# A change to a kernel

A Trainium2 kernel in raw Bass. Each change is traced through the code before it is run; then its result is given, and at the end why.

## The inputs

From the reference program:

~~~python
D_MODEL = 1024
BATCH = 1
SEQ = 256
DEPTH = 2
D_FF = 2816
NORM_EPS = 1e-6
LRU_WIDTH = 512
LRU_HEADS = 8
LRU_HEAD_DIM = LRU_WIDTH // LRU_HEADS
LRU_CONV_WIDTH = 4
LRU_C = 8.0
MLA_HEADS = 8
QK_NOPE_DIM = 64
QK_ROPE_DIM = 32
V_HEAD_DIM = 64
Q_LORA_RANK = 384
KV_LORA_RANK = 256
ROPE_THETA = 10000.0
Q_BLOCK = 128
CONV_CH = 512
CONV_WIDTH = 31
N_BRANCH = 3
IN_A = 2 * LRU_WIDTH
IN_B = Q_LORA_RANK + KV_LORA_RANK + QK_ROPE_DIM
IN_C = 2 * CONV_CH
IN_G = N_BRANCH * D_MODEL
D_IN = IN_A + IN_B + IN_C + IN_G
MAX_POS_OFFSET = 4096
HEAD_DIM = 64
FOX_HEADS = 4
NSA_HEADS = 8
NSA_KV_GROUPS = 2
DIL_HEADS = 4
MIX_WIDTH = (FOX_HEADS + NSA_HEADS + DIL_HEADS) * HEAD_DIM
DIL_PATTERNS = ((128, 1), (512, 4), (2048, 16))
ROPE_THETA_2 = 500000.0
ROPE_DIM = HEAD_DIM // 4
CMP_BLOCK = 32
CMP_STRIDE = 16
CMP_HIDDEN = 4 * HEAD_DIM
SEL_BLOCK = 64
SEL_TOPK = 16
NSA_WINDOW = 512
CONV_WIDTH_2 = 3
RMS_EPS = 1e-6
NEG_INF = -1e30
FORCE_SCORE = 1e9
N_IN = sum(IN_SPLITS)
def setup_inputs(seed=0):
    out = dict(first_inputs(seed))
    for name, value in second_inputs(seed + 1).items():
        if name != "x":
            out[name + "_2"] = value
    return out
def setup_inputs(seed=0):
    import zlib
    import numpy as np
    out = dict(_drawn_inputs(seed))
    spreads = {}
    factors = {'ffn1_norm': 3.328,
     'lru_b_gate': 32.303,
     'q_norm': 8.0,
     'kv_norm': 5.043,
     'conv_ln_g': 2.842,
     'ffn2_norm': 3.959,
     'b_nsa_gate_2': 8.0,
     'cmp_pos_k_2': 4.987,
     'conv_b_2': 4.937,
     'conv_ln_b': 5.925,
     'conv_b_out': 3.657}
    for name, (base, spread) in spreads.items():
        noise = np.random.default_rng([zlib.crc32(name.encode()), seed]).standard_normal(out[name].shape)
        drawn = base * np.exp(spread * noise) if base else spread * noise
        out[name] = __import__('jax').numpy.asarray(drawn.astype(out[name].dtype))
    for name, factor in factors.items():
        out[name] = (out[name] * factor).astype(out[name].dtype)
    return out
~~~

## The kernel

This version passes the check below. Parts that the changes do not touch are left out, as marked.

~~~python
import concourse.bass as bass
from concourse import mybir
from contextlib import ExitStack
import numpy as np
F32 = mybir.dt.float32
F32R = mybir.dt.float32r
I32 = mybir.dt.int32
ACT = mybir.ActivationFunctionType
ALU = mybir.AluOpType
AX = mybir.AxisListType
T = 256
P = 128
D = 1024
KT = D // P
DEPTH = 2
FF = 2816
FT = FF // P
# ... lines 18 to 20 left out
SPLIT_SLOTS = 4
AHEAD = 3
FFN_AHEAD = 4
# ... lines 24 to 27 left out
RAW_UNITS2 = 3
LOG_EXP = "natural_log_exp_and_others"
# ... lines 30 to 48 left out
    at, out = 0, {}
# ... lines 50 to 92 left out
        self.freed_until, main, last, self.before = {"a": 0, "v": 0}, 0, {}, {}
# ... lines 94 to 126 left out
        self.marks, self.last = marks, last
class Signal:
    def __init__(self, sem, per, ahead=0):
        self.sem, self.per, self.ahead = sem, per, ahead
# ... lines 131 to 138 left out
    last = {("lr", 0): ("li", 1), ("uq", 0): ("uq", 1), ("uq", 2): ("uq", 3), ("uk", 0): ("uv", 1)}
# ... lines 140 to 153 left out
VB_COLS = 288
# ... lines 155 to 193 left out
FFN2_AT = len(UNIT_ORDER2)
# ... lines 195 to 208 left out
ALL_UNITS = UNITS1 * DEPTH + UNITS2 * DEPTH
LAYER1_AT = [l * len(UNITS1) for l in range(DEPTH)]
LAYER2_AT = [DEPTH * len(UNITS1) + l * len(UNITS2) for l in range(DEPTH)]
def build(nc, io):
    with ExitStack() as ctx:
        def sbuf(name, shape, dt=F32, stack=ctx):
            return stack.enter_context(nc.sbuf_tensor(name, shape, dt))
        raw = sbuf("raw", [P, RAW_SLOTS, 16 * P])
        w_hi = sbuf("w_hi", [P, SPLIT_SLOTS, 16 * P], F32R)
        w_lo = sbuf("w_lo", [P, SPLIT_SLOTS, 16 * P], F32R)
        x = sbuf("x", [P, KT, T])
        h_hi = sbuf("h_hi", [P, KT, T], F32R)
        h_lo = sbuf("h_lo", [P, KT, T], F32R)
# ... lines 222 to 226 left out
        std = sbuf("std", [P, T])
        rinv = sbuf("rinv", [P, T + 2])
        trig1 = sbuf("trig1", [P, T])
        cos2 = sbuf("cos2", [P, T])
        sin2 = sbuf("sin2", [P, T])
# ... lines 232 to 309 left out
        banks = [ctx.enter_context(nc.psum_tensor(f"bank{b}", [P, 512], F32)) for b in range(8)]
# ... lines 311 to 320 left out
        class Work:
            def __init__(self, tag, steps, *rules):
                self.g = Groups(steps, *rules)
                self.done_sem = signal(f"group_done_{tag}", self.g.marks, ahead=1)
# ... lines 325 to 328 left out
            def done(self, layer, group, more=0):
                return self.done_sem(layer, self.g.mark[group] + more)
# ... lines 331 to 337 left out
            def wait_banks_free(self, pe, layer, groups, taken=()):
# ... lines 339 to 351 left out
            def taken(self, layer, group, more=0):
                who, n = self.g.freer[group]
                return self.freed[who](layer, n + more)
        work1 = Work("1", layer_steps1())
# ... lines 356 to 358 left out
        turned = signal("turned")
        pos_in = signal("pos_in")
        turned2 = signal("turned2")
        trig_ready = signal("trig_ready")
# ... lines 363 to 373 left out
        n1 = Norms("1", 3, 3)
# ... lines 375 to 419 left out
        work2 = Work("2", layer_steps2(), FREER2, FIXED_BANK2)
        stream = Stream(ALL_UNITS, [(work1, l, mark) for l in range(DEPTH) for mark in used_marks1(work1.g.mark)]
                        + [(work2, l, mark) for l in range(DEPTH) for mark in used_marks2(work2.g.mark)])
        n2 = Norms("2", 4, 2)
        consts2_in = signal("consts2_in")
        trig2_ready = signal("trig2_ready")
# ... lines 426 to 457 left out
        def load_unit(sp, s, src, more=0):
            n = stream.units[s] * P
            if s >= RAW_SLOTS:
                sp.wait_ge(stream.lo_ready.sem, more + (s - RAW_SLOTS + 1))
            sp.dma_start(raw[:, s % RAW_SLOTS, 0:n], src).then_inc(stream.raw_full[s % RAW_SLOTS].sem, 16)
        def split_hi(act, s, more=0, half=0):
            n, before = stream.units[s] * P, s - SPLIT_SLOTS
            act.wait_ge(stream.raw_full[s % RAW_SLOTS].sem, half * 16 + 16 * (s // RAW_SLOTS + 1))
            if before >= 0:
                work, l, mark = stream.used[before]
                act.wait_ge(*work.done_sem(l, more + mark))
            act.activation(w_hi[:, s % SPLIT_SLOTS, 0:n], raw[:, s % RAW_SLOTS, 0:n], ACT.Copy).then_inc(stream.hi_ready.sem, 1)
        def split_lo(dve, s, more=0):
            n = stream.units[s] * P
            dve.wait_ge(stream.hi_ready.sem, more + (s + 1))
            dve.tensor_tensor(w_lo[:, s % SPLIT_SLOTS, 0:n], raw[:, s % RAW_SLOTS, 0:n],
                              w_hi[:, s % SPLIT_SLOTS, 0:n].bitcast(F32), ALU.subtract).then_inc(stream.lo_ready.sem, 1)
        def weights_ready(pe, s, more=0):
            pe.wait_ge(stream.lo_ready.sem, more + (s + 1))
        class Splitter:
            def __init__(self, one, units):
                self.one, self.next, self.units = one, 0, units
            def until(self, s):
                while self.next <= min(s, self.units - 1):
                    self.one(self.next)
                    self.next += 1
        def product(pe, out, s, block, x_hi, x_lo, start, stop, skip=False):
            hi = w_hi[:, s % SPLIT_SLOTS, block * P:block * P + P]
            lo = w_lo[:, s % SPLIT_SLOTS, block * P:block * P + P]
            pe.matmul(out, hi, x_hi, start=start, stop=False, skip_group_check=skip)
            pe.matmul(out, hi, x_lo, start=False, stop=False, skip_group_check=skip)
            return pe.matmul(out, lo, x_hi, start=False, stop=stop, skip_group_check=skip)
        def first_products(pe, nm, work, l, m, groups, stat):
            outs = [(work.out(g)[:, half * T:half * T + T], s, half) for g, s in groups for half in range(2)]
            for k in range(KT):
                pe.wait_ge(*nm.h_hi_ready(l, KT * m + k + 1))
                for out, s, half in outs:
                    at = slice((half * KT + k) * P, (half * KT + k + 1) * P)
                    pe.matmul(out, w_hi[:, s % SPLIT_SLOTS, at], h_hi[:, k], start=k == 0 and half == 0, stop=False,
                              skip_group_check=half == 1)
                    pe.matmul(out, w_lo[:, s % SPLIT_SLOTS, at], h_hi[:, k], start=False, stop=False, skip_group_check=half == 1)
            stat()
            for n, (out, s, half) in enumerate(outs):
                for k in range(KT):
                    if n == 0:
                        pe.wait_ge(*nm.h_ready(l, KT * m + k + 1))
                    at = slice((half * KT + k) * P, (half * KT + k + 1) * P)
                    last = pe.matmul(out, w_hi[:, s % SPLIT_SLOTS, at], h_lo[:, k], start=False, stop=k == KT - 1,
                                     skip_group_check=half == 1)
                if half:
                    last.then_inc(work.done_sem.sem, 1)
        def by_tiles(pe, work, l, groups, tile_ready, tile_used=None, stat_after=None, stat=None):
            outs = [(work.out(g)[:, half * T:half * T + T], s, half) for g, s in groups for half in range(2)]
            for k in range(KT):
                pe.wait_ge(*tile_ready(k))
                for n, (out, s, half) in enumerate(outs):
                    at = slice((half * KT + k) * P, (half * KT + k + 1) * P)
                    skip = half == 1
                    pe.matmul(out, w_hi[:, s % SPLIT_SLOTS, at], h_hi[:, k], start=k == 0 and half == 0, stop=False, skip_group_check=skip)
                    pe.matmul(out, w_hi[:, s % SPLIT_SLOTS, at], h_lo[:, k], start=False, stop=False, skip_group_check=skip)
                    last = pe.matmul(out, w_lo[:, s % SPLIT_SLOTS, at], h_hi[:, k], start=False, stop=k == KT - 1, skip_group_check=skip)
                    if k == KT - 1 and half:
                        last.then_inc(work.done_sem.sem, 1)
                if tile_used is not None and k < KT - 1:
# ... lines 522 to 524 left out
        def tokens_product(pe, out, s, at, width, x_hi, x_lo, start, stop):
            hi = w_hi[:, s % SPLIT_SLOTS, at:at + width]
            lo = w_lo[:, s % SPLIT_SLOTS, at:at + width]
# ... lines 528 to 530 left out
        def norm_pe(pe, work, nm, l, n, tokens=False):
            pe.wait_ge(*nm.sq_summed(l, KT * n + KT))
            pe.wait_ge(*work.bank_free(l, ("stat", n)))
            bank = work.out(("stat", n))
            last_sq = sq[:, (KT - 1) % 2]
            pe.matmul(bank[:, 0:T], ones, acc[:], start=True, stop=False)
            pe.wait_ge(*nm.sq_ready(l, KT * n + KT))
            last = pe.matmul(bank[:, 0:T], ones, last_sq, start=False, stop=True)
            if tokens:
                for q in range(2):
# ... lines 541 to 548 stand in the diff
            act.activation(into[:, 0:width], into[:, 0:width], ACT.Exp, scale=-0.5).then_inc(nm.std_ready.sem, 1)
        def gain1(l, n, t):
            return const[:, bass.ds(t + (CONST["gain1"] + KT * (3 * l + n)), 1)]
        def gain2(l, m, t):
            return const[:, bass.ds(t + (CONST["gain2"] + KT * (2 * l + m)), 1)]
        def raw_high(act, nm, t, gain):
            act.activation(h_hi[:, t], x[:, t], ACT.Identity, scale=gain).then_inc(nm.h_hi_ready.sem, 1)
        def raw_low(dve, nm, l, m, t, gain):
            dve.wait_ge(*nm.h_hi_ready(l, t + (KT * m + 1)))
            dve.scalar_tensor_tensor(h_lo[:, t], x[:, t], gain, h_hi[:, t].bitcast(F32), ALU.mult,
                                     ALU.subtract).then_inc(nm.h_ready.sem, 1)
        def scale_x(pool, nm, l, std_at):
# ... lines 561 to 568 stand in the diff
        def true_low(dve, nm, l, gain):
            for t in range(KT):
                dve.wait_ge(*nm.true_hi_ready(l, t + 1))
                dve.scalar_tensor_tensor(h_lo[:, t], scr[:, t], gain(t), h_hi[:, t].bitcast(F32), ALU.mult,
                                         ALU.subtract).then_inc(nm.true_ready.sem, 1)
        def square(act, nm, l, k, src, parity):
            act.wait_ge(*nm.sq_summed(l, k - 2))
            act.activation(sq[:, parity], src, ACT.Square).then_inc(nm.sq_ready.sem, 1)
        def sum_squares(pool, nm, l, first_k):
            pool.drain()
            pool.wait_ge(*nm.sq_ready(l, first_k + 1))
            pool.tensor_tensor(acc[:], sq[:, 0], sq[:, 1], ALU.add).then_inc(nm.sq_summed.sem, 2)
            for t in range(2, KT - 1):
                pool.drain()
                pool.wait_ge(*nm.sq_ready(l, first_k + t))
                pool.tensor_tensor(acc[:], acc[:], sq[:, t % 2], ALU.add).then_inc(nm.sq_summed.sem, 2 if t == KT - 2 else 1)
        def by_r(n):
            return rinv[:, 0:T].unsqueeze(1).to_broadcast([P, n, T])
        def halves(ap):
            return ap.rearrange("p (a t) -> p a t", t=T)
        def ffn_pe(pe, work, nm, l, w, at, n, m, hidden, raw_units):
            up, down = f"up{w}", f"down{w}"
            def up_unit(j, more):
                s = at + j
                weights_ready(pe, s, more)
                out = banks[j % 4]
                for half in range(2):
                    for k in range(KT):
# ... lines 597 to 604 stand in the diff
                norm_pe(pe, work, nm, l, n)
                weights_ready(pe, at + 2)
                by_tiles(pe, work, l, [((up, 2), at + 2)], raw_ready, nm.raw_used)
                weights_ready(pe, at + 3)
                by_tiles(pe, work, l, [((up, 3), at + 3)], lambda k: nm.true_ready(l, k + 1))
                with pe.Fori(0, 4) as it:
                    for u in range(4):
                        pe.wait_ge(*work.taken(l, (up, 0), it * 4 + u))
                        up_unit(4 + u, it * 4)
                for j in range(20, FT):
# ... lines 615 to 621 stand in the diff
                        up_unit(2 + u, it * 4)
# ... lines 623 to 629 stand in the diff
                        weights_ready(pe, s, it * 4)
                        pe.wait_ge(*hidden(l, w * FT + (half + 1) * HALF - 3 * half))
                        for b in range(HALF):
                            k = half * HALF + b
                            if k >= FT - 3:
                                pe.wait_ge(*hidden(l, w * FT + k + 1))
                            last = product(pe, banks[2 + g][:, 0:T], s, b, hid_hi[:, k], hid_lo[:, k],
                                           k == 0, k == FT - 1)
                        last.then_inc(work.done_sem.sem, 1)
        def ffn_act(act, l, w, at, then, split):
            up, down, work = f"up{w}", f"down{w}", work1
            def gated(j, more, parity, split_next):
                act.wait_ge(*work.taken(l, (up, 0), more + j))
                act.activation(scaled[:, parity, 0:T], scaled[:, parity, 0:T], ACT.Silu).then_inc(silu_ready.sem, 1)
                split_next()
                act.wait_ge(*hid_made(l, more + (w * FT + j + 1)))
                act.activation(hid_hi[:, more + j], hid[:, parity], ACT.Copy).then_inc(hid_hi_ready.sem, 1)
            with act.Fori(0, 4) as it:
                for u in range(4):
                    gated(u, it * 4, u % 2, lambda: split_hi(act, at + u + FFN_AHEAD, it * 4, it * 2))
# ... lines 650 to 655 stand in the diff
                act.wait_ge(*work.taken(l, (down, 0), more + t))
                square(act, n1, l2, more + (KT * n2_ + t + 1), x[:, more + t], t % 2)
                raw_high(act, n1, more + t, gain1(l2, n2_, more + t))
            with act.Fori(0, 3) as it:
                for g in range(2):
                    split_hi(act, base + 2 * g, it * 4, it * 2)
# ... lines 662 to 671 stand in the diff
                bank = banks[j % 4]
                dve.wait_ge(*work.done(l, (up, 0), more + j))
                dve.tensor_tensor(halves(scaled[:, parity]), halves(bank[:, :]), by_r(2),
                                  ALU.mult).then_inc(work.freed["v"].sem, 1)
                if before:
                    low_part(j - 1, more)
                dve.wait_ge(*silu_ready(l, more + (w * FT + j + 1)))
# ... lines 679 to 685 left out
            dve.wait_ge(*n1.std_ready(l, n + 1))
            for j in range(2):
                gated(j, 0, j % 2, lambda: split.until(at + j + FFN_AHEAD), j > 0)
            with dve.Fori(0, 4) as it:
                for u in range(2, 6):
                    gated(u, it * 4, u % 2, lambda: split_lo(dve, at + u + FFN_AHEAD, it * 4))
            split.next = at + 18 + FFN_AHEAD
            for j in range(18, FT):
                gated(j, 0, j % 2, lambda: split.until(at + j + FFN_AHEAD))
            low_part(FT - 1, 0)
            base = at + FT + FFN_AHEAD
            l2, n2_ = then
            def residual(t, more):
                dve.wait_ge(*work.done(l, (down, 0), more * 2 + 2 * t))
                dve.scalar_tensor_tensor(x[:, more + t], banks[2 + t % 2][:, 0:T], 0.5, x[:, more + t], ALU.mult,
                                         ALU.add).then_inc(work.freed["v"].sem, 1)
            with dve.Fori(0, 3) as it:
                for g in range(2):
                    split_lo(dve, base + 2 * g, it * 4)
                    residual(g, it * 2)
# ... lines 706 to 716 stand in the diff
            with sp.Fori(0, (count - skip) // 2) as it:
                for u in range(skip, skip + 2):
                    load_unit(sp, at + u, src[it * 2 + u], it * 2)
        def scores_pe(pe, work, l, g, q, k):
            pe.wait_ge(*work.bank_free(l, g))
            out = work.out(g)
            pe.matmul(out[:, 0:P], q[:, 0:P], k[:, 0:P], start=True, stop=True)
            pe.matmul(out[:, P:3 * P], q[:, P:2 * P], k[:, 0:2 * P], start=True, stop=True).then_inc(work.done_sem.sem, 1)
        def transpose_pe(pe, work, l, g, ready, probs, parity):
# ... lines 726 to 729 left out
            last.then_inc(work.done_sem.sem, 1)
        def values_pe(pe, out, v, probs_t, parity, start=True):
            pe.matmul(out, v[0], probs_t[:, parity, 0:T], start=start, stop=False, skip_group_check=not start)
            return pe.matmul(out[:, P:T], v[1], probs_t[:, parity, T:T + P], start=False, stop=True,
                             skip_group_check=not start)
# ... lines 735 to 751 left out
        def softmax_dve_sums(dve, row, parity, ready, signal_, gates=None):
# ... lines 753 to 755 left out
            if gates is not None:
# ... lines 757 to 772 left out
        def mixer1_pe(pe, l):
            work, at1 = work1, LAYER1_AT[l] + MIX1_AT
# ... lines 775 to 780 left out
            for kind, i in STEPS1[3:]:
# ... lines 782 to 784 left out
                if kind in ("stat_lat", "stat_mu", "stat_ln"):
                    if kind == "stat_lat":
                        pe.wait_ge(*work.taken(l, ("pb", 2)))
# ... lines 788 to 799 left out
                    last.then_inc(work.done_sem.sem, 1)
                    continue
                if kind == "S":
                    pe.wait_ge(*q_ready(l, i // 2 + 1))
                    if i == 0:
                        pe.wait_ge(*key_rope_ready(l, 1))
                        pe.wait_ge(*work.taken(l, ("uk", 1)))
# ... lines 807 to 811 left out
                if kind == "V":
                    pe.wait_ge(*work.taken(l, ("T", 2 * i + 1)))
                    pe.wait_ge(*work.bank_free(l, g))
                    if i == 0:
                        pe.wait_ge(*work.taken(l, ("uv", 1)))
# ... lines 817 to 820 left out
                    last.then_inc(work.done_sem.sem, 1)
# ... lines 822 to 867 left out
                last.then_inc(work.done_sem.sem, 1)
# ... lines 869 to 871 left out
        def mixer1_act(act, l, split):
            work, at1 = work1, LAYER1_AT[l] + MIX1_AT
            for kind, i in EVAC1:
# ... lines 875 to 910 left out
                elif kind == "pc":
                    act.wait_ge(*work.done(l, g))
                    if i >= 2:
                        act.wait_ge(*work.taken(l, ("pc", i - 2)))
                    act.activation(gate[:, i % 2], out[:, T:2 * T], ACT.Sigmoid, bias=col("b_pc", 4 + i)).then_inc(sig_ready.sem, 1)
                elif kind == "pa":
                    if i < RAW_UNITS1:
                        act.wait_ge(*work.taken(l, g))
# ... lines 919 to 938 left out
                elif kind in ("lr", "li"):
                    act.wait_ge(*work.done(l, g))
                    into, bias = (r_g, "lru_br") if kind == "lr" else (i_g, "lru_bi")
# ... lines 942 to 984 left out
                elif kind == "stat_ln":
# ... lines 986 to 989 left out
                    act.activation(std[:], std[:], ACT.Exp, scale=-0.5).then_inc(ln_std.sem, 1)
# ... lines 991 to 1036 left out
        def mixer1_dve(dve, l, split):
# ... lines 1038 to 1059 left out
            for kind, i in EVAC1:
# ... lines 1061 to 1064 left out
                if kind == "pa":
# ... lines 1066 to 1079 left out
                    if i < RAW_UNITS1:
                        dve.wait_ge(*work.done(l, g))
                        dve.tensor_tensor(pad_r[:, i, LRU_TAPS - 1:], out[:, 0:T], rinv[:, 0:T], ALU.mult)
                        dve.tensor_tensor(gelu[:, i], out[:, T:2 * T], rinv[:, 0:T], ALU.mult).then_inc(work.freed_sem(g), 1)
                        dve.wait_ge(*pa_ready(l, i + 1))
                    else:
                        dve.wait_ge(*work.taken(l, g))
# ... lines 1087 to 1111 left out
                elif kind == "stat_lat":
                    split.until(at1 + UNIT_OF["pc", 0] + AHEAD)
                    dve.wait_ge(*lat_std(l, 1))
                    for t in range(5):
                        gain = col("q_norm", t) if t < 3 else col("kv_norm", t - 3)
# ... lines 1117 to 1123 left out
                elif kind == "pc":
# ... lines 1125 to 1127 left out
                    if i == 1:
                        dve.tensor_tensor(rope_t[64:96, 0, 0:T], key_pe[64:96], trig1[64:96], ALU.mult)
                        dve.tensor_tensor(rope_t[64:96, 1, 0:T], key_pe[96:128], trig1[96:128], ALU.mult).then_inc(key_terms.sem, 1)
# ... lines 1131 to 1157 left out
                elif kind in ("A", "B", "C"):
# ... lines 1159 to 1166 left out
                    if kind == "C":
                        if i:
                            low_merged(i - 1)
                        dve.wait_ge(*work.taken(l, g))
# ... lines 1171 to 1185 left out
                elif kind == "stat_mu":
                    dve.wait_ge(*work.done(l, g))
                    dve.tensor_scalar(std[:], out[:, 0:T], 1.0 / 512, None, ALU.mult).then_inc(work.freed_sem(g), 1)
# ... lines 1189 to 1227 left out
        def mixer2_pe(pe, l):
# ... lines 1229 to 1234 left out
            for kind, i in STEPS2[2:]:
# ... lines 1236 to 1256 left out
                elif kind in ("va", "vb"):
                    s = at2 + UNIT_OF2[kind, 0]
                    weights_ready(pe, s + 1)
                    width = 512 if kind == "va" else VB_COLS
# ... lines 1261 to 1310 left out
                elif kind in ("V", "W"):
                    what, _, e = HEADS2[i]
                    values = head2(i)[3]
                    into = out[64 * e:64 * e + 64, 0:T]
                    more = what == "win"
                    pe.matmul(into, values[0], probs_t2[:, i % 2, 0:T], start=not more, stop=False, skip_group_check=more)
                    last = pe.matmul(into[:, P:T], values[1], probs_t2[:, i % 2, T:T + P], start=False, stop=True,
                                     skip_group_check=more)
# ... lines 1319 to 1322 left out
                elif kind in ("K", "O"):
                    if kind == "K" or i == 0:
                        pe.wait_ge(*o2_split(l, O_NEEDS[i if kind == "K" else KT - 1]))
                    for t in range(KT) if kind == "K" else O2_UNITS[i]:
                        for j in [i] if kind == "K" else [KT - 2, KT - 1]:
                            k, half, s = O_ORDER[j], t % 2, at2 + UNIT_OF2["O", t // 2]
                            at = slice((half * KT + k) * P, (half * KT + k + 1) * P)
                            into, hi, lo = banks[t // 2][:, half * T:half * T + T], w_hi[:, s % SPLIT_SLOTS, at], w_lo[:, s % SPLIT_SLOTS, at]
# ... lines 1331 to 1334 left out
                last.then_inc(work.done_sem.sem, 1)
# ... lines 1336 to 1343 left out
        def mixer2_act(act, l, split):
            work, at2 = work2, LAYER2_AT[l]
            for kind, i in STEPS2:
# ... lines 1347 to 1368 left out
                elif kind == "va":
                    act.activation(v2a[:, i], out[:, :], ACT.Identity, scale=rinv[:, T + i:T + i + 1]).then_inc(work.freed_sem(g), 1)
# ... lines 1371 to 1373 left out
                elif kind == "vb":
                    act.activation(v2b[:, i], out[:, 0:VB_COLS], ACT.Identity,
                                   scale=rinv[:, T + i:T + i + 1]).then_inc(work.freed_sem(g), 1)
# ... lines 1377 to 1412 left out
        def mixer2_dve(dve, l, split):
# ... lines 1414 to 1425 left out
            dve.wait_ge(*n2.std_ready(l, 1))
            for kind, i in STEPS2:
# ... lines 1428 to 1439 left out
                if kind == "R":
                    tiles = ROTATED[i]
                    n, width = len(tiles), len(tiles) * T
                    part = feat[:, tiles[0]:tiles[0] + n]
# ... lines 1444 to 1447 left out
                    dve.tensor_tensor(rot, out[:, 0:width].rearrange("p (a t) -> p a t", t=T), wide(sin2), ALU.mult).then_inc(work.freed_sem(g), 1)
                    dve.tensor_tensor(part, part, wide(cos2), ALU.mult)
                    dve.drain()
                    dve.tensor_tensor(part, part, rot, ALU.add).then_inc(rotated.sem, 1)
# ... lines 1452 to 1467 left out
                elif g == ("vb", 1):
                    dve.wait_ge(*work.taken(l, g))
                    bias = v2("b_nsa", width=24).unsqueeze(1).to_broadcast([P, 2, 24])
                    dve.tensor_tensor(gates2[:], v2b[:, :, 256:280], bias, ALU.add).then_inc(gate_sums.sem, 1)
                elif kind == "ct":
                    dve.wait_ge(*work.taken(l, g))
# ... lines 1474 to 1476 left out
                elif kind == "c2":
                    dve.wait_ge(*work.taken(l, g))
# ... lines 1479 to 1536 left out
                elif kind == "O":
                    for half, t in enumerate(O2_UNITS[i]):
                        dve.wait_ge(*n2.sq_ready(l, KT + O2_UNITS[i][1] + 1))
# ... lines 1540 to 1545 left out
                elif kind == "J":
                    pair = scr[:, 2 * i:2 * i + 2]
                    dve.wait_ge(*work.taken(l, ("W", 8 * i + 7)))
# ... lines 1549 to 1554 left out
        def post_norm_dve(dve, l, n, low):
            dve.wait_ge(*n2.std_ready(l, n + 1))
            pair = lambda ap, t: ap[:, t:t + 2]
            def normalise(t):
                dve.tensor_tensor(pair(scr, t), pair(scr, t), std[:].unsqueeze(1).to_broadcast([P, 2, T]), ALU.mult)
                dve.drain()
            normalise(0)
            for t in range(0, KT, 2):
# ... lines 1563 to 1565 left out
                if low is not None:
# ... lines 1567 to 1569 left out
        def raw_of_new(act, l, m):
            for t in range(KT):
                act.wait_ge(*x_new(l, m * KT + t + 1))
                raw_high(act, n2, t, gain2(l, m, t))
                square(act, n2, l, KT * 2 * m + t + 1, x[:, t], t % 2)
        def gate_half(j):
            return hid[:, j % 2] if j < RAW_UNITS2 else scaled[:, j % 2, 0:T]
        def ffn2_act(act, l, split):
            up, down, work, at = "up0", "down0", work2, LAYER2_AT[l] + FFN2_AT
# ... lines 1579 to 1583 left out
            def gated(j, more, split_next):
                parity, raw_ = j % 2, j < RAW_UNITS2
                src = scaled[:, parity] if raw_ else banks[j % 4]
# ... lines 1587 to 1589 left out
                act.wait_ge(*(work.taken(l, (up, j)) if raw_ else work.done(l, (up, min(j, 4)), more + max(j - 4, 0))))
# ... lines 1591 to 1596 left out
                act.wait_ge(*(raw_taps_ready(l, j + 1) if raw_ else work.taken(l, (up, 0), more + j)))
                act.activation(silu, silu, ACT.Silu).then_inc(silu2_ready.sem, 1)
            for j in range(4):
                gated(j, 0, lambda: split.until(at + j + FFN_AHEAD))
            with act.Fori(0, 4) as it:
                for u in range(4, 8):
                    gated(u, it * 4, lambda: split_hi(act, at + u + FFN_AHEAD, it * 4, it * 2))
            split.next = at + 20 + FFN_AHEAD
            for j in range(20, FT):
                gated(j, 0, lambda: split.until(at + j + FFN_AHEAD))
            high_part(FT - 1, 0)
            base = at + FT + FFN_AHEAD
            def output(t, more):
                act.wait_ge(*work.done(l, (down, 0), more * 2 + 2 * t))
                square(act, n2, l, more + (KT * 3 + t + 1), banks[2 + t % 2][:, 0:T], t % 2)
                act.activation(scr[:, more + t], banks[2 + t % 2][:, 0:T], ACT.Identity,
                               scale=v2("norm3", more + t)).then_inc(work.freed["a"].sem, 1)
            with act.Fori(0, 3) as it:
                for g in range(2):
                    split_hi(act, base + 2 * g, it * 4, it * 2)
# ... lines 1617 to 1626 stand in the diff
            def low_part(j, more):
                dve.wait_ge(*hid2_hi_ready(l, more + (j + 1)))
                dve.tensor_tensor(hid_lo[:, more + j], hid[:, j % 2], hid_hi[:, more + j].bitcast(F32),
                                  ALU.subtract).then_inc(hid2_ready.sem, 1)
            def gated(j, more, split_next):
                out, parity, silu = banks[j % 4], j % 2, gate_half(j)
                if j < RAW_UNITS2:
                    dve.wait_ge(*work.done(l, (up, j)))
# ... lines 1635 to 1637 left out
                for back in (1, 2):
                    for half, into in enumerate((silu, conv2[:, parity])):
                        part = into[:, back:T]
                        last = dve.scalar_tensor_tensor(part, out[:, half * T:half * T + T - back],
                                                        wcol(more + j, half, 2 - back), part, ALU.mult, ALU.add)
                    if back == 1:
                        dve.drain()
                last.then_inc(raw_taps_ready.sem if j < RAW_UNITS2 else work.freed["v"].sem, 1)
# ... lines 1646 to 1650 left out
            for j in range(4):
                gated(j, 0, lambda: split.until(at + j + FFN_AHEAD))
            with dve.Fori(0, 4) as it:
                for u in range(4, 8):
                    gated(u, it * 4, lambda: split_lo(dve, at + u + FFN_AHEAD, it * 4))
            split.next = at + 20 + FFN_AHEAD
            for j in range(20, FT):
                gated(j, 0, lambda: split.until(at + j + FFN_AHEAD))
            low_part(FT - 1, 0)
            base = at + FT + FFN_AHEAD
            with dve.Fori(0, 3) as it:
# ... lines 1662 to 1668 stand in the diff
            e.drain()
            e.tensor_scalar(whole, table, phase, 1.0 / TWO_PI, ALU.add, ALU.mult)
            e.drain()
            e.tensor_scalar(whole, whole, MAGIC, None, ALU.add)
            e.drain()
            e.tensor_scalar(whole, whole, -MAGIC, None, ALU.add)
            for less in (6.28125, 0.0019350051879882812, 3.019915981956753e-07):
                e.drain()
                e.tensor_scalar(part, whole, -less, None, ALU.mult)
                e.drain()
                e.tensor_tensor(table, table, part, ALU.add)
# ... lines 1680 to 1686 left out
        final_gain = lambda t: gain1(DEPTH, 0, t)
        xv = lambda ap: ap.rearrange("p (k t) -> p k t", k=KT)
        def packed(w, units, at, l, count=1):
# ... lines 1690 to 1692 left out
        block = ctx.enter_context(nc.Block())
        @block.sync
        def _(sp):
            sp.dma_start(x[:], xv(io["x"])).then_inc(x_in.sem, 16)
            sp.dma_start(const[:], io["const"]).then_inc(consts_in.sem, 16)
            for l in range(DEPTH):
# ... lines 1699 to 1712 left out
            for l in range(DEPTH):
                for s in range(FFN2_AT):
                    load_unit(sp, LAYER2_AT[l] + s, packed(io["w2"], UNITS2, s, l)[0])
                    if s == 3:
                        if l == 0:
                            sp.wait_ge(*work1.done(DEPTH - 1, ("down1", KT - 1)))
                            sp.dma_start(const2[:], io["const2"]).then_inc(consts2_in.sem, 16)
                            sp.wait_ge(*vec_free(DEPTH, 0))
# ... lines 1721 to 1723 left out
                load_loop(sp, packed(io["w2"], UNITS2, FFN2_AT, l, FT), LAYER2_AT[l] + FFN2_AT, FT)
                load_loop(sp, packed(io["w2"], UNITS2, FFN2_AT + FT, l, 2 * KT), LAYER2_AT[l] + FFN2_AT + FT, 2 * KT)
            for t in range(0, KT, 2):
                sp.wait_ge(*x_new(DEPTH, t + 2))
                sp.dma_start(xv(io["out"])[:, t:t + 2], x[:, t:t + 2]).then_inc(out_done.sem, 16)
            sp.wait_ge(out_done.sem, 16 * KT // 2)
        @block.tensor
        def _(pe):
            pe.wait_ge(consts_in.sem, 16)
            for l in range(DEPTH):
                ffn_pe(pe, work1, n1, l, 0, LAYER1_AT[l], 0, 0, hid_ready, 0)
                mixer1_pe(pe, l)
                ffn_pe(pe, work1, n1, l, 1, LAYER1_AT[l] + FFN1_AT, 2, 2, hid_ready, 0)
            norm_pe(pe, work1, n1, DEPTH, 0)
            for l in range(DEPTH):
                mixer2_pe(pe, l)
                norm_pe(pe, work2, n2, l, 1)
                ffn_pe(pe, work2, n2, l, 0, LAYER2_AT[l] + FFN2_AT, 2, 1, hid2_ready, RAW_UNITS2)
                norm_pe(pe, work2, n2, l, 3)
# ... lines 1743 to 1753 stand in the diff
                norm_act_root(act, work1, n1, l, 0, rinv)
                act.preload_act_table_set(SILU)
# ... lines 1756 to 1764 stand in the diff
                split.until(at + FFN1_AT + FFN_AHEAD - 1)
# ... lines 1766 to 1789 stand in the diff
            for s in (work1.done_sem, work1.freed["v"], work1.freed["a"], n1.sq_summed, vec_free,
                      work2.done_sem, work2.freed["v"], work2.freed["a"], n2.sq_summed, vec2_free):
                dve.sem_inc(s.sem, s.per)
            dve.wait_ge(consts_in.sem, 16)
            dve.wait_ge(x_in.sem, 16)
            for t in range(KT):
                raw_low(dve, n1, 0, 0, t, gain1(0, 0, t))
            split.until(FFN_AHEAD - 1)
            for l in range(DEPTH):
# ... lines 1799 to 1801 left out
                true_low(dve, n1, l, lambda t: gain1(l, 1, t))
                if l == 0:
                    dve.wait_ge(*trig_ready(0, 1))
                mixer1_dve(dve, l, split)
                dve.drain().then_inc(vec_free.sem, 1)
                split.until(at + FFN1_AT + FFN_AHEAD - 1)
                ffn_dve(dve, l, 1, at + FFN1_AT, 2, (l + 1, 0), split)
            dve.wait_ge(*n1.std_ready(DEPTH, 1))
            for t in range(KT + 2):
                if t < KT:
                    dve.scalar_tensor_tensor(x[:, t], x[:, t], final_gain(t), std[:], ALU.mult, ALU.mult).then_inc(x_new.sem, 1)
# ... lines 1813 to 1818 stand in the diff
                dve.wait_ge(*vec2_full(l, 16))
                mixer2_dve(dve, l, split)
# ... lines 1821 to 1826 stand in the diff
        @block.gpsimd
        def _(pool):
            pool.wait_ge(consts_in.sem, 16)
            sum_squares(pool, n1, 0, 1)
            pool.wait_ge(pos_in.sem, 32)
            pool.tensor_copy(scr[:, 1], pos_i)
            pool.tensor_copy(cos2[:], pos2_i)
            pool.tensor_copy(sin2[:], pos2_i)
            pool.drain()
            rotary(pool, trig1[:], scr[:, 1], whole2, part2, c1("freq1"), c1("phase1"), turned)
            pool.drain()
            rotary(pool, cos2[:], cos2[:], whole2, part2, c1("freq_c"), c1("phase_c"), turned2)
            pool.drain()
            rotary(pool, sin2[:], sin2[:], whole2, part2, c1("freq_s"), c1("phase_s"), turned2)
            for l in range(DEPTH):
                sum_squares(pool, n1, l, KT + 1)
                scale_x(pool, n1, l, 2)
                mixer1_pool(pool, l)
                sum_squares(pool, n1, l, 2 * KT + 1)
                sum_squares(pool, n1, l, 3 * KT + 1)
            for l in range(DEPTH):
                for n in range(4):
                    sum_squares(pool, n2, l, KT * n + 1)
                    if n == 2:
                        scale_x(pool, n2, l, 3)
# ... lines 1852 to 1861 left out
        for half in range(2):
# ... lines 1863 to 1868 left out
def mixer1_units(i, l):
# ... lines 1870 to 1879 left out
    for part in range(2):
# ... lines 1881 to 2030 left out
~~~

## The check

Each version is built for the chip and then run in the instruction-level simulator with its race detector on. The run must end, and the outputs must be finite and agree with the reference within bounds. A version can fail by a data race, a semaphore race, a deadlock, NaN or inf, wrong values, a read of memory that it has not written, or a refusal by the build. The simulator fills memory that was never written with NaN and refuses most reads of bytes that still belong to an earlier tile.

## Change 1, to the kernel above

~~~diff
--- before.py
+++ after.py
@@ -541,8 +541,9 @@
                     pe.matmul(bank[:, T + q:T + q + 1], acc[:, q * P:(q + 1) * P], ones[:, 0:1], start=True, stop=False)
                     last = pe.matmul(bank[:, T + q:T + q + 1], last_sq[:, q * P:(q + 1) * P], ones[:, 0:1], start=False, stop=True)
             last.then_inc(work.done_sem.sem, 1)
-        def norm_act_root(act, work, nm, l, n, into, width=T):
-            act.preload_act_table_set(LOG_EXP)
+        def norm_act_root(act, work, nm, l, n, into, width=T, loaded=False):
+            if not loaded:
+                act.preload_act_table_set(LOG_EXP)
             act.wait_ge(*work.done(l, ("stat", n)))
             act.activation(into[:, 0:width], work.out(("stat", n))[:, 0:width], ACT.Ln, scale=1.0 / D, bias=eps_col)
             act.drain().then_inc(work.freed_sem(("stat", n)), 1)
@@ -561,8 +562,10 @@
             pool.wait_ge(*nm.std_ready(l, std_at))
             for t in range(KT):
                 pool.tensor_tensor(scr[:, t], x[:, t], rinv[:, 0:T], ALU.mult).then_inc(nm.x_scaled.sem, 1)
-        def true_high(act, nm, l, gain, work, last_raw):
+        def true_high(act, nm, l, gain, work, last_raw, beside=None):
             for t in range(KT):
+                if t == KT // 2 and beside is not None:
+                    beside()
                 act.wait_ge(*nm.x_scaled(l, t + 1))
                 act.wait_ge(*(nm.raw_used(l, t + 1) if t < KT - 1 else work.done(l, last_raw)))
                 act.activation(h_hi[:, t], scr[:, t], ACT.Identity, scale=gain(t)).then_inc(nm.true_hi_ready.sem, 1)
@@ -597,8 +600,27 @@
                         last = product(pe, out[:, half * T:half * T + T], s, half * KT + k, h_hi[:, k], h_lo[:, k],
                                        k == 0, k == KT - 1)
                 last.then_inc(work.done_sem.sem, 1)
+            def opening_unit(j):
+                s = at + j
+                pe.wait_ge(stream.hi_ready.sem, s + 1)
+                for half in range(2):
+                    for k in range(KT):
+                        if j == 0 and half == 0:
+                            pe.wait_ge(*nm.h_ready(l, KT * m + k + 1))
+                        out, block = banks[j][:, half * T:half * T + T], slice((half * KT + k) * P, (half * KT + k + 1) * P)
+                        for part in (h_hi, h_lo):
+                            pe.matmul(out, w_hi[:, s % SPLIT_SLOTS, block], part[:, k], start=k == 0 and half == 0 and part is h_hi,
+                                      stop=False, skip_group_check=half == 1)
+                weights_ready(pe, s)
+                for half in range(2):
+                    for k in range(KT):
+                        out, block = banks[j][:, half * T:half * T + T], slice((half * KT + k) * P, (half * KT + k + 1) * P)
+                        last = pe.matmul(out, w_lo[:, s % SPLIT_SLOTS, block], h_hi[:, k], start=False, stop=k == KT - 1,
+                                         skip_group_check=half == 1)
+                last.then_inc(work.done_sem.sem, 1)
             work.wait_banks_free(pe, l, [(up, j) for j in range(4)])
-            weights_ready(pe, at + 1)
+            if at:
+                weights_ready(pe, at + 1)
             if raw_units:
                 raw_ready = lambda k: nm.h_ready(l, KT * m + k + 1)
                 by_tiles(pe, work, l, [((up, j), at + j) for j in range(2)], raw_ready)
@@ -615,7 +637,12 @@
                     pe.wait_ge(*work.taken(l, (up, j - 4)))
                     up_unit(j, 0)
             else:
-                first_products(pe, nm, work, l, m, [((up, j), at + j) for j in range(2)], lambda: norm_pe(pe, work, nm, l, n))
+                if at:
+                    first_products(pe, nm, work, l, m, [((up, j), at + j) for j in range(2)], lambda: norm_pe(pe, work, nm, l, n))
+                else:
+                    opening_unit(0)
+                    opening_unit(1)
+                    norm_pe(pe, work, nm, l, n)
                 with pe.Fori(0, 5) as it:
                     for u in range(4):
                         pe.wait_ge(*work.taken(l, (up, 0), it * 4 + (2 + u - 4)))
@@ -623,7 +650,7 @@
             with pe.Fori(0, KT // 2) as it:
                 for g in range(2):
                     if work.g.freer[down, 0][0] != "v":
-                        pe.wait_ge(*work.taken(l, (up, FT - 1)))
+                        pe.wait_ge(*work.taken(l, (up, FT - 4 + g)))
                     pe.wait_ge(*work.taken(l, (down, 0), it * 2 + (g - 2)))
                     for half in range(2):
                         s = at + FT + 2 * g + half
@@ -650,6 +677,13 @@
             split.next = at + 16 + FFN_AHEAD
             for j in range(16, FT):
                 gated(j, 0, j % 2, lambda: split.until(at + j + FFN_AHEAD))
+            if l == 0 and w == 0:
+                act.wait_ge(*turned(0, 1))
+                act.activation(trig1[:], trig1[:], ACT.Sin).then_inc(trig_ready.sem, 1)
+            if l == 0 and w == 1:
+                act.wait_ge(*turned2(0, 2))
+                act.activation(cos2[:], cos2[:], ACT.Sin)
+                act.activation(sin2[:], sin2[:], ACT.Sin).then_inc(trig2_ready.sem, 1)
             base = at + FT + FFN_AHEAD
             l2, n2_ = then
             def residual(t, more):
@@ -662,10 +696,14 @@
                     residual(g, it * 2)
                     split_hi(act, base + 2 * g + 1, it * 4, it * 2)
             split.next = base + 12
-            for t in (6, 7):
-                split.until(base + 2 * t)
-                residual(t, 0)
-                split.until(base + 2 * t + 1)
+            split.until(base + 12)
+            residual(6, 0)
+            split.until(base + 13)
+            if l2 == DEPTH:
+                act.preload_act_table_set(LOG_EXP)
+            residual(7, 0)
+            if l2 < DEPTH:
+                split.until(base + 15)
         def ffn_dve(dve, l, w, at, n, then, split):
             up, down, work = f"up{w}", f"down{w}", work1
             def gated(j, more, parity, split_next, before=True):
@@ -706,11 +744,14 @@
                     split_lo(dve, base + 2 * g + 1, it * 4)
                     raw_low(dve, n1, l2, n2_, it * 2 + g, gain1(l2, n2_, it * 2 + g))
             split.next = base + 12
-            for t in (6, 7):
-                split.until(base + 2 * t)
-                residual(t, 0)
-                raw_low(dve, n1, l2, n2_, t, gain1(l2, n2_, t))
-                split.until(base + 2 * t + 1)
+            split.until(base + 12)
+            residual(6, 0)
+            raw_low(dve, n1, l2, n2_, 6, gain1(l2, n2_, 6))
+            split.until(base + 13)
+            residual(7, 0)
+            raw_low(dve, n1, l2, n2_, 7, gain1(l2, n2_, 7))
+            if l2 < DEPTH:
+                split.until(base + 15)
         def load_loop(sp, src, at, count, skip=0):
             for u in range(skip):
                 load_unit(sp, at + u, src[u])
@@ -1617,10 +1658,11 @@
                     output(g, it * 2)
                     split_hi(act, base + 2 * g + 1, it * 4, it * 2)
             split.next = base + 12
-            for t in (6, 7):
-                split.until(base + 2 * t)
-                output(t, 0)
-                split.until(base + 2 * t + 1)
+            split.until(base + 12)
+            output(6, 0)
+            split.until(base + 13)
+            act.preload_act_table_set(LOG_EXP)
+            output(7, 0)
         def ffn2_dve(dve, l, split):
             up, work, at = "up0", work2, LAYER2_AT[l] + FFN2_AT
             wcol = lambda j, half, tap: v2("conv_w", j + tap * 2 * FT + half * FT)
@@ -1662,7 +1704,7 @@
                 for u in range(4):
                     split_lo(dve, base + u, it * 4)
             split.next = base + 12
-            split.until(base + 15)
+            split.until(base + 13)
         MAGIC = 1.5 * 2 ** 23
         def rotary(e, table, pos, whole, part, freq, phase, done):
             e.tensor_scalar(table, pos, freq, None, ALU.mult)
@@ -1743,11 +1785,14 @@
         @block.scalar
         def _(act):
             split = Splitter(lambda s: split_hi(act, s), len(ALL_UNITS))
+            act.preload_act_table_set(LOG_EXP)
             act.wait_ge(consts_in.sem, 16)
             act.wait_ge(x_in.sem, 16)
             for t in range(KT):
+                raw_high(act, n1, t, gain1(0, 0, t))
+            split.until(1)
+            for t in range(KT):
                 square(act, n1, 0, t + 1, x[:, t], t % 2)
-                raw_high(act, n1, t, gain1(0, 0, t))
             for l in range(DEPTH):
                 at = LAYER1_AT[l]
                 split.until(at + FFN_AHEAD - 1)
@@ -1756,9 +1801,6 @@
                 ffn_act(act, l, 0, at, (l, 1), split)
                 norm_act_root(act, work1, n1, l, 1, rinv)
                 true_high(act, n1, l, lambda t: gain1(l, 1, t), work1, ("pa", RAW_UNITS1 - 1))
-                if l == 0:
-                    act.wait_ge(*turned(0, 1))
-                    act.activation(trig1[:], trig1[:], ACT.Sin).then_inc(trig_ready.sem, 1)
                 act.wait_ge(*vec_full(l, 16))
                 mixer1_act(act, l, split)
                 act.drain().then_inc(vec_free.sem, 1)
@@ -1766,24 +1808,23 @@
                 norm_act_root(act, work1, n1, l, 2, rinv)
                 act.preload_act_table_set(SILU)
                 ffn_act(act, l, 1, at + FFN1_AT, (l + 1, 0), split)
-            norm_act_root(act, work1, n1, DEPTH, 0, std)
-            act.wait_ge(*turned2(0, 2))
-            act.activation(cos2[:], cos2[:], ACT.Sin)
-            act.activation(sin2[:], sin2[:], ACT.Sin).then_inc(trig2_ready.sem, 1)
+            norm_act_root(act, work1, n1, DEPTH, 0, std, loaded=True)
             for l in range(DEPTH):
                 raw_of_new(act, l, 0)
-                norm_act_root(act, work2, n2, l, 0, rinv, T + 2)
+                split.until(LAYER2_AT[l] + AHEAD)
+                norm_act_root(act, work2, n2, l, 0, rinv, T + 2, loaded=True)
                 act.wait_ge(*vec2_full(l, 16))
                 mixer2_act(act, l, split)
                 norm_act_root(act, work2, n2, l, 1, std)
                 raw_of_new(act, l, 1)
                 split.until(LAYER2_AT[l] + FFN2_AT + FFN_AHEAD - 1)
                 norm_act_root(act, work2, n2, l, 2, rinv)
-                true_high(act, n2, l, lambda t: gain2(l, 1, t), work2, ("up0", RAW_UNITS2 - 1))
+                true_high(act, n2, l, lambda t: gain2(l, 1, t), work2, ("up0", RAW_UNITS2 - 1),
+                          lambda: split.until(LAYER2_AT[l] + FFN2_AT + FFN_AHEAD))
                 act.preload_act_table_set(SILU)
                 ffn2_act(act, l, split)
                 act.drain().then_inc(vec2_free.sem, 1)
-                norm_act_root(act, work2, n2, l, 3, std)
+                norm_act_root(act, work2, n2, l, 3, std, loaded=True)
         @block.vector
         def _(dve):
             split = Splitter(lambda s: split_lo(dve, s), len(ALL_UNITS))
@@ -1813,6 +1854,7 @@
                 if t >= 2:
                     raw_low(dve, n2, 0, 0, t - 2, gain2(0, 0, t - 2))
             for l in range(DEPTH):
+                split.until(LAYER2_AT[l] + AHEAD)
                 if l == 0:
                     dve.wait_ge(*trig2_ready(0, 1))
                     dve.wait_ge(consts2_in.sem, 16)
@@ -1821,6 +1863,7 @@
                 post_norm_dve(dve, l, 1, lambda t: raw_low(dve, n2, l, 1, t, gain2(l, 1, t)))
                 split.until(LAYER2_AT[l] + FFN2_AT + FFN_AHEAD - 1)
                 true_low(dve, n2, l, lambda t: gain2(l, 1, t))
+                split.until(LAYER2_AT[l] + FFN2_AT + FFN_AHEAD)
                 ffn2_dve(dve, l, split)
                 dve.drain().then_inc(vec2_free.sem, 1)
                 post_norm_dve(dve, l, 3, (lambda t: raw_low(dve, n2, l + 1, 0, t, gain2(l + 1, 0, t))) if l + 1 < DEPTH else None)
~~~

### Trace

1. Hunks in order.
- `norm_act_root` gains `loaded`, which skips the LOG_EXP preload.
- `true_high` gains `beside`, called at t == 4.
- `ffn_pe` gains `opening_unit(j)`: banks 0 and 1, `hi_ready`, `lo_ready`, `h_ready`, `done_sem`. `weights_ready(at + 1)` runs only if `at`.
- The else branch: `first_products` runs only if `at`; otherwise `opening_unit(0)`, `opening_unit(1)`, `norm_pe`.
- The down loop waits on `(up, FT - 4 + g)`.
- `ffn_act` takes the Sin of trig1, cos2 and sin2. Its tail and `ffn_dve`'s stop at base+13 when `l2 == DEPTH`.
- `ffn2_act` and `ffn2_dve` stop at base+13.
- Scalar block: early preload, raw_high before squares, the Sin code removed, `split.until(LAYER2_AT[l] + AHEAD)`, `beside` and `loaded=True` uses.
- Vector block: two matching `split.until` calls.

2. `loaded=True` uses. For `n1, DEPTH, 0` the preload now sits before `residual(7, 0)`, which uses Square and Identity. The Trainium skill's ScalarE page lists cheap functions as filler in every set, so no other set comes between. For n2 n=0, `raw_of_new` and the splits use Identity, Square and Copy only. For n=3, the preload before `output(7, 0)` is followed by Square and Identity. The active set stays LOG_EXP at each Ln.

3. Opening unit, accumulation. Bank 0, half 0, k=0, h_hi has start=True; all 47 others have start=False. Half 1 writes columns 256..511, whose bits that start cleared (the skill's PSUM page: first_mm clears the whole 2 KiB bank in the written quadrants), so the first write there overwrites. Each half receives hi·h_hi, hi·h_lo and lo·h_hi over k=0..7. The arithmetic is that of `first_products`.

4. Opening unit, operands. `at` is 0 only for l=0, w=0. s=0 waits `hi_ready` 1, s=1 waits 2; lo waits are 1 and 2 through `weights_ready`. h tiles: j=0, half 0 waits `h_ready(0, k+1)` for each k, and `raw_low` itself waited on `h_hi_ready`, so both h parts are covered for every later use on the in-order PE.

5. Opening unit, increments. Is the order of `done_sem` increments preserved? In `first_products`, `stat()` is called between the first matmuls and the closing ones. `norm_pe` ends in `last.then_inc(work.done_sem.sem, 1)`, and only after it do the closing matmuls run `if half: last.then_inc(work.done_sem.sem, 1)`. The old sequence at each layer-1 FFN is therefore stat, up 0, up 1, up 2 and so on. The new one for l=0, w=0 is up 0, up 1, stat, up 2.

6. Which order do the marks encode? `layer_steps1` is left out, but printed users fix it. `ffn_dve` waits `work.done(l, (up, 0), more + j)` for j=0..21, so the up marks are taken as contiguous, with no stat between up 1 and up 2. By contrast `ffn2_act` uses `(up, min(j, 4))` with an offset, because work2 does interleave stat. The old PE code increments stat before up 0, and it was correct only if stat is marked one below up 0. The same marks serve layer 1, w=0, which still calls `first_products`. No hunk changes marks, nor are they different for l=0. So stat 0 has mark M, up 0 M+1, up 1 M+2, with M the first of the layer.

7. Run the new order with M=1, relative to the layer-0 base.
- `opening_unit(0)` completes: count 1.
- `opening_unit(1)` completes: count 2.
- `norm_pe` completes: count 3.
- First Fori trip, up 2: count 4, equal to M+3 and back in step.

ScalarE executes `act.wait_ge(*work.done(l, ("stat", n)))`, which asks for 1. This is met by unit 0's last matmul. Then `act.activation(into..., work.out(("stat", n))[:, 0:width], ACT.Ln...)` reads the stat bank.

8. Could another wait hold that read back until the stat product? Before the wait ScalarE does raw_high, splits 0 and 1, eight squares and splits 2 and 3; squares wait only on `sq_summed` from Pool. None of these depends on PE's stat matmuls, which come after unit 1's 48 matmuls. PE in `norm_pe` waits on `sq_summed`, `bank_free` and `sq_ready`; none waits for this Ln. PE's `matmul(bank[:, 0:T], ones, acc...)` and the Ln read of the same bank are unordered. If ScalarE arrives early it reads a bank not yet written in this run; if late, the value is right by timing alone. The race exists on either schedule.

9. The vector side: up 0 asks for 2, and gets it only when up 1 is done, which is harmless. up 1 asks for 3 (stat done), also after up 1. Totals agree, so there is no hang. The fault is confined to the stat wait.

10. Down loop. Bank 2 is last used by up 18 and bank 3 by up 19 (18%4=2, 19%4=3). FT-4+g gives 18 and 19, the right frees. Banks 0 and 1 are still read by up 20 and 21 and are not touched by the down products.

11. Split deferral. base = at+26 and the FFN ends at at+38, so base+12 is LAYER2_AT and base+15 is LAYER2_AT+3 = LAYER2_AT+AHEAD. The new `split.until` calls on both engines finish exactly those units. `raw_of_new` waits on `x_new` and DVE's raw_low waits on raw_high, both before the splits, so no cycle forms.

12. `beside` at t=4 splits unit at+4, whose slot held at+0. It waits for up 0 of work2, which `by_tiles` finishes before the stat product, so it is met. DVE splits it after true_low, and `gated(0)` then finds nothing to do.

13. Sin moves. trig1 waits on `turned`; Pool reaches that after only the first sum_squares and `pos_in`. cos2 and sin2 wait on `turned2`, also produced before Pool's layer loop. `trig_ready` and `trig2_ready` still increment once. Where whole2 and part2 lie is left out.

14. Weighing. The reordered increment in step 7 lets the first Ln read the stat bank with nothing ordering it after the matmuls that write it. A detector that follows semaphore ordering should report this in the first norm. A NaN from an unwritten bank is the rival symptom, dependent on arrival time. The increments of step 7 all come from one in-order engine, so it is less a semaphore race than a data race. The forecast is a data race on the stat PSUM bank.

Verdict before the run: it fails with a data race (chance of passing: 5 in 100).

### Result

The version read memory that it had not written, or went out of bounds.

~~~text
RuntimeError: Attempt to read data for psum tensor bank7 (id: 8) accessed memory that's uninitialized
~~~

## Trying a fix

Steps 5 to 8 found this fault: `opening_unit(0)` satisfies the `("stat", n)` wait, so Ln reads the stat bank, likely bank7, before its product. The repair must restore the increment order stat, up 0, up 1 while keeping the early `w_hi` products.

~~~diff
--- before.py
+++ after.py
@@ -612,4 +612,6 @@
                             pe.matmul(out, w_hi[:, s % SPLIT_SLOTS, block], part[:, k], start=k == 0 and half == 0 and part is h_hi,
                                       stop=False, skip_group_check=half == 1)
+            def closing_unit(j):
+                s = at + j
                 weights_ready(pe, s)
                 for half in range(2):
@@ -644,4 +646,6 @@
                     opening_unit(1)
                     norm_pe(pe, work, nm, l, n)
+                    closing_unit(0)
+                    closing_unit(1)
                 with pe.Fori(0, 5) as it:
                     for u in range(4):
~~~

`norm_pe` now makes the first increment, and the two `w_lo` passes make the next two, matching the marks. The three open groups use separate banks, so no start flag clears another's bits. ScalarE's squares and Pool's sums need neither closing pass, so no wait cycle appears. The remaining risk is a fault elsewhere that the early stop hid: the moved Sin calls with left-out scratch placement, the deferred splits, or the relaxed down wait. Those read as ordered in the printed code. Chance of passing: 85 in 100.

The patched version passed the check.

The run confirms that the restored increment order passes the check; the patched version was not run on a chip. It cures the fault, since ScalarE's stat wait now counts the stat product itself. All 32 `w_lo` matmuls now stand behind `norm_pe`, so their place before the stat product is given up; the early `w_hi` products stay. That the stat bank is separate from banks 0 and 1 rests on left-out lines. The other hunks passed only together.

## Why change 1 failed

The rule is in the code: `done_sem` is a counter, so a wait on a mark is a wait on how many groups have ended, in a fixed order. The old `first_products` protected the Ln read: it calls `stat()` before the matmuls that carry `then_inc(work.done_sem.sem, 1)`.

A chip could be harmed: the Trainium skill's PSUM page says a bank keeps whatever an earlier kernel left, or reads 0.0 in a fresh process, so an `ACT.Ln` that came before the stat matmuls would make `rinv` from wrong sums without an error.

The trace in hindsight. The cause was reached in steps 5 to 8; the wrong turn is the choice of symptom in step 14, "A NaN from an unwritten bank is the rival symptom, dependent on arrival time", against the ranking of a data race first. It was assumed that the detector would report the unordered pair before anything else.

Step 8 had already said that an early ScalarE "reads a bank not yet written in this run". The printed code shows how wide that window is. The wait is met when `opening_unit(0)` ends, and `opening_unit(1)` must still pass its waits on `hi_ready` and `lo_ready` and issue 48 matmuls before `norm_pe` touches the bank. This is also the first norm of the program, so no earlier stat group had filled it. A read of never-written memory was therefore the first thing to meet, unless ScalarE came late.

The symptom was also misnamed: the check refuses such a read outright, so no NaN needs to reach an output. The pass of the patched version agrees with step 10, where FT-4+g gives up 18 and 19, and with the split counts of step 11.

To carry over. Where one counting semaphore marks groups by position, write out the increment order before and after a reordering and find which increment now meets each wait. If the early read is the first use of its bank, forecast an unwritten read ahead of a race.
